# A change to a kernel

A Trainium2 kernel in Tile for eight cores. Each change is traced through the code before it is run; then its result is given, and at the end why.

## The inputs

From the reference program:

~~~python
D_MODEL = 1024
BATCH = 1
SEQ = 256
DEPTH = 2
N_EVEN = (DEPTH + 1) // 2
N_ODD = DEPTH // 2
EPS = 1e-6
GRID_W = 64
MEM_LEN = 256
MEM_HEADS = 4
MEM_HEAD_DIM = 64
MEM_WIDTH = MEM_HEADS * MEM_HEAD_DIM
NA_HEADS = 12
NA_HEAD_DIM = 64
NA_WIDTH = NA_HEADS * NA_HEAD_DIM
NA_WIN_ROWS = 8
NA_WIN_COLS = 16
NA_QBLOCK = 16
NA_BAND = 32
GLA_HEADS = 4
GLA_DK = 96
GLA_DV = 192
GLA_KW = GLA_HEADS * GLA_DK
GLA_VW = GLA_HEADS * GLA_DV
GLA_GATE_RANK = 16
GLA_GATE_NORM = 16.0
GLA_CHUNK = 64
D_FF = 2816
N_EXPERTS = 8
TOP_K = 2
D_FF_EXPERT = 3584
MOE_BLOCK = 256
MIX_WIDTH = NA_WIDTH + MEM_WIDTH
EVEN_IN = 3 * NA_WIDTH + MEM_WIDTH
ODD_IN = 2 * GLA_KW + 2 * GLA_VW + 2 * GLA_GATE_RANK + MEM_WIDTH
kernel_name = "hybrid_natten_gla_moe_encoder"
_drawn_inputs = setup_float32
def setup_float32(seed: int = 0) -> dict:
    key = jax.random.key(0)
    ks = iter(jax.random.split(key, 32))
    D = D_MODEL
    def nrm(shape, scale):
        return scale * jax.random.normal(next(ks), shape, jnp.float32)
    def gain(shape):
        return 1.0 + nrm(shape, 0.02)
    return {
        "x": nrm((BATCH, SEQ, D), 1.0),
        "mem": nrm((BATCH, MEM_LEN, D), 1.0),
        "even_norm1": gain((N_EVEN, D)),
        "even_w_in": nrm((N_EVEN, D, EVEN_IN), D ** -0.5),
        "even_rpb": nrm((N_EVEN, NA_HEADS, 2 * NA_WIN_ROWS - 1, 2 * NA_WIN_COLS - 1), 0.2),
        "even_w_out": nrm((N_EVEN, MIX_WIDTH, D), MIX_WIDTH ** -0.5),
        "even_norm2": gain((N_EVEN, D)),
        "even_w_gate": nrm((N_EVEN, D, D_FF), D ** -0.5),
        "even_w_up": nrm((N_EVEN, D, D_FF), D ** -0.5),
        "even_w_down": nrm((N_EVEN, D_FF, D), D_FF ** -0.5),
        "odd_norm1": gain((N_ODD, D)),
        "odd_w_in": nrm((N_ODD, D, ODD_IN), D ** -0.5),
        "odd_w_gk_fwd": nrm((N_ODD, GLA_GATE_RANK, GLA_KW), GLA_GATE_RANK ** -0.5),
        "odd_b_gk_fwd": nrm((N_ODD, GLA_KW), 0.1),
        "odd_w_gk_bwd": nrm((N_ODD, GLA_GATE_RANK, GLA_KW), GLA_GATE_RANK ** -0.5),
        "odd_b_gk_bwd": nrm((N_ODD, GLA_KW), 0.1),
        "odd_g_norm": gain((N_ODD, GLA_DV)),
        "odd_w_out": nrm((N_ODD, MIX_WIDTH, D), MIX_WIDTH ** -0.5),
        "odd_norm2": gain((N_ODD, D)),
        "odd_w_router": nrm((N_ODD, D, N_EXPERTS), D ** -0.5),
        "odd_w_gate": nrm((N_ODD, N_EXPERTS, D, D_FF_EXPERT), D ** -0.5),
        "odd_w_up": nrm((N_ODD, N_EXPERTS, D, D_FF_EXPERT), D ** -0.5),
        "odd_w_down": nrm((N_ODD, N_EXPERTS, D_FF_EXPERT, D), D_FF_EXPERT ** -0.5),
        "mem_norm": gain((D,)),
        "w_mem_kv": nrm((D, 2 * MEM_WIDTH), D ** -0.5),
        "final_norm": gain((D,)),
    }
def setup_float32(seed=0):
    import zlib
    import numpy as np
    out = dict(_drawn_inputs(seed))
    spreads = {}
    factors = {'even_norm1': 2.964,
     'odd_b_gk_fwd': 17.678,
     'mem_norm': 8.0,
     'final_norm': 21.973,
     'even_norm2': 5.982,
     'odd_w_gk_fwd': 7.024,
     'odd_w_gk_bwd': 8.0,
     'odd_b_gk_bwd': 8.0,
     'odd_g_norm': 59.508,
     'odd_norm2': 8.0,
     'odd_norm1': 2.762}
    for name, (base, spread) in spreads.items():
        noise = np.random.default_rng([zlib.crc32(name.encode()), seed]).standard_normal(out[name].shape)
        drawn = base * np.exp(spread * noise) if base else spread * noise
        out[name] = __import__('jax').numpy.asarray(drawn.astype(out[name].dtype))
    for name, factor in factors.items():
        out[name] = (out[name] * factor).astype(out[name].dtype)
    return out
def setup_inputs():
    return {k: jnp.asarray(v).astype(jnp.bfloat16) for k, v in setup_float32(0).items()}
~~~

## The kernel

This version passes the check below. Parts that the changes do not touch are left out, as marked.

~~~python
from concourse import mybir
import concourse.bass as bass
import numpy as np
A = mybir.AluOpType
F = mybir.ActivationFunctionType
AX = mybir.AxisListType
bf = mybir.dt.bfloat16
f32 = mybir.dt.float32
i32 = mybir.dt.int32
hp = mybir.dt.float16
ALL = ("core_a", "core_b", "hbm")
GROUPS = [list(range(8))]
EPS = 1e-6
NB = 88
OVER = 84
def input_shard_spec():
    return {
        "odd_w_gate": (None, ALL, None, None),
        "odd_w_up": (None, ALL, None, None),
        "odd_w_down": (None, ALL, None, None),
        "even_w_gate": (None, None, ALL),
        "even_w_up": (None, None, ALL),
        "even_w_down": (None, ALL, None),
        "even_w_out": (None, None, ALL),
        "odd_w_out": (None, None, ALL),
    }
def _const_table():
# ... lines 28 to 37 left out
    for k, v in parts.items():
        offs[k] = (o, o + v.shape[1])
        o += v.shape[1]
        cols.append(v)
    return np.concatenate(cols, 1).astype(np.float32), offs
def kernel(tc, ins, outs):
    nc = tc.nc
    V, S, T, G, SP = nc.vector, nc.scalar, nc.tensor, nc.gpsimd, nc.sync
# ... lines 46 to 48 left out
    ds = bass.ds
    ET = mybir.EngineType
# ... lines 51 to 53 left out
    with es:
        P = es.enter_context(tc.sbuf_pool(name="persist", bufs=1))
        pp = es.enter_context(tc.psum_pool(name="ps", bufs=1))
        def bank(dt=f32):
            n = 512 if dt == f32 else 1024
            return pp.tile([128, n], dt, name="b", tag="b", bufs=8)
        wg = P.tile([128, 8, 3584], bf, name="wg")
        wu = P.tile([128, 8, 3584], bf, name="wu")
        cst = P.tile([128, table.shape[1]], bf, name="cst")
        tri = P.tile([128, 960], bf, name="tri")
        C = {k: cst[:, a:b] for k, (a, b) in offs.items()}
        C |= dict(below=tri[:, 0:64], fwd=tri[:, 64:192], tf=tri[:, 192:576], tb=tri[:, 576:960])
        rows = P.tile([128, 1], f32, name="rows")
        ident = C["ident"]
        identh = P.tile([128, 128], hp, name="identh")
        idf = P.tile([128, 128], f32, name="idf")
        onesh = P.tile([128, 1], hp, name="onesh")
        ones16 = P.tile([128, 128], bf, name="ones16")
        ones = P.tile([128, 1], bf, name="ones")
        iota = P.tile([128, 256], bf, name="iota")
        epsc = P.tile([128, 1], f32, name="epsc")
# ... lines 75 to 80 left out
        def triangles():
            lo, hi = slice(0, 64), slice(64, 128)
            def put(dst, part, cols, op, val):
                G.tensor_scalar(dst, iota[part, cols], rows[part], val, op0=op, op1=A.mult)
            tf, tb, fwd, below, every = C["tf"], C["tb"], C["fwd"], C["below"], slice(0, 128)
            put(tf[:, 0:128], every, every, A.is_lt, 1 / 16)
            put(tf[:, 256:384], every, every, A.is_ge, 1 / 16)
            put(tb[:, 0:128], every, every, A.is_le, 1 / 16)
            put(tb[:, 256:384], every, every, A.is_gt, 1 / 16)
            for m, v in ((tf[:, 128:256], 0.0), (tb[:, 128:256], 0.0), (fwd, 1.0)):
                G.memset(m, v)
            put(tf[hi, 192:256], hi, hi, A.is_ge, 1 / 16)
            put(tf[lo, 128:192], lo, lo, A.is_lt, -1 / 16)
            put(tb[lo, 128:192], lo, lo, A.is_le, 1 / 16)
            put(tb[hi, 192:256], hi, hi, A.is_gt, -1 / 16)
            for h in (lo, hi):
                put(fwd[h, h], h, h, A.is_ge, 1.0)
                put(below[h], h, h, A.is_lt, 1.0)
        EXP_LN, EXP_TANH = "natural_log_exp_and_others", "exp_and_others"
        def small(n, name, dt=f32):
            return P.tile([128, n], dt, name=name)
        def rsqrt(ss, n, mul, name, keep=False):
            x = small(n, name + "x")
            y = small(n, name + "y")
            V.tensor_scalar(x[:], ss, mul, EPS, op0=A.mult, op1=A.add)
            G.tensor_tensor(y[:], x[:], mhalf[:, 0:n], op=A.pow)
            return x if keep else None, y
        mhalf = small(2, "mhalf")
        G.memset(mhalf[:], -0.5)
        def rsqrt_act(ss, mul, name):
            x, y = small(2, name + "x"), small(2, name + "y")
            S.activation(x[:], ss, F.Ln, bias=epsc[:], scale=mul)
            S.activation(y[:], x[:], F.Exp, scale=-0.5)
            return y
        def exchange(dst, src, pattern, kind="repeat", pre=(), then=()):
            with tc.collective(replica_groups=GROUPS, shared_outs=[dst], sems=1) as cc:
                (recv,) = cc.sems
                shake = next(i for i in reversed(nc.cur_bb.bb.instructions) if "RemoteDMA" in type(i).__name__)
                with tc.issue_after(shake):
                    for d, _ in pre:
                        G.memset(gate_of(d), 0.0)
                inc = cc.remote_dma_broadcast_einops(dst, src, remote_sem=recv, **{kind: pattern})
                for d, _ in then:
                    tc.keep_in_program_order(G.memset(gate_of(d), 0.0))
                cc.wait_inc(recv, inc, acquire=[dst])
            load(pre)
            load(then)
        wgs = ins["odd_w_gate"][0, 0].rearrange("(k p) n -> p k n", p=128)
        wus = ins["odd_w_up"][0, 0].rearrange("(k p) n -> p k n", p=128)
        quarters = []
        for c in range(7):
            for t_, s_ in ((wg, wgs), (wu, wus)):
                for o in (c * 512, c * 512 + 256):
                    quarters += [(t_, s_, o, 0), (t_, s_, o, 4)]
        def gate_of(d):
            return d[0:1, 0, 0:1] if len(d.shape) == 3 else d[0:1, 0:1]
        def take(n):
            items = []
            while n > 0:
                t_, s_, o, k = quarters.pop(0)
                e = 4
                n -= 1
                if k == 0 and n > 0:
                    quarters.pop(0)
                    n -= 1
                    e = 8
                items.append((t_[:, k:k + e, o:o + 256], s_[:, k:k + e, o:o + 256]))
            return items
        def load(items):
            for d, s_ in items:
                SP.dma_start(out=d, in_=s_)
        Ectx = contextlib.ExitStack()
        E = Ectx.enter_context(tc.sbuf_pool(name="early", bufs=1))
        E1ctx = contextlib.ExitStack()
        E1 = E1ctx.enter_context(tc.sbuf_pool(name="stage1", bufs=1))
        ordered.enter_context(tc.manual_schedule(engines={ET.PE, ET.DVE, ET.Activation, ET.SP}))
        x = ins["x"]
        mem = ins["mem"]
        x_sb = E1.tile([128, 2, 1024], bf, name="x_sb")
        SP.dma_start(out=x_sb[:, 0, :], in_=x[0, 0:128, :])
        zz = E1.tile([128, 512], bf, name="zz")
        V.memset(zz[:], 0.0)
        SP.dma_start(out=x_sb[:, 1, :], in_=x[0, 128:256, :])
        SP.dma_start(out=cst[:], in_=ctab[:, :])
        mem_sb = E1.tile([128, 2, 1024], bf, name="mem_sb")
        pid = SP.partition_id()
        jj = SP.snap(pid // 2)
        hf = SP.snap(pid % 2)
        pidv = V.partition_id()
        hfv = V.snap(pidv % 2)
        pidp = T.partition_id()
        hfp = T.snap(pidp % 2)
        graw = E1.tile([40, 128], bf, name="graw")
        S.dma_start(out=graw[0:8, :], in_=ins["even_norm1"][0].rearrange("(k p) -> k p", p=128))
        S.preload_act_table_set(EXP_LN)
        S.dma_start(out=graw[32:40, :], in_=ins["mem_norm"].rearrange("(k p) -> k p", p=128))
        for i, n in enumerate(["even_norm2", "odd_norm1", "odd_norm2"]):
            S.dma_start(out=graw[8 + i * 8:16 + i * 8, :], in_=ins[n][0].rearrange("(k p) -> k p", p=128))
        wkv = E1.tile([128, 8, 128], bf, name="wkv")
        wmv = ins["w_mem_kv"].rearrange("(k p) n -> p k n", p=128)
        w1 = wu[:, :, 2752:3584]
        win = ins["even_w_in"][0].rearrange("(k p) n -> p k n", p=128)
        SP.dma_start(out=w1[:, :, 0:256], in_=win[:, :, ds(jj * 192, 256)])
        SP.dma_start(out=w1[:, :, 256:512], in_=win[:, :, ds(jj * 192 + 768, 256)])
        for t in range(2):
            SP.dma_start(out=mem_sb[:, t, :], in_=mem[0, t * 128:(t + 1) * 128, :])
        SP.dma_start(out=w1[:, :, 768:832], in_=win[:, :, ds(jj * 64 + 2304, 64)])
        rawb = E1.tile([128, 3, 157], bf, name="rawb")
        bias = E1.tile([128, 3, 4, 64], bf, name="bias")
        rpb = ins["even_rpb"]
        pidg = G.partition_id()
        jjg, hfg = G.snap(pidg // 2), G.snap(pidg % 2)
        for qr in range(2):
            off = (jjg * 45 + 7 - hfg * 2 - qr) * 31 - 48
            G.dma_start(out=rawb[qr * 64:(qr + 1) * 64], in_=bass.AP(rpb, off, [[1, 64], [465, 3], [1, 157]]))
        SP.dma_start(out=wkv[:, :, 0:64], in_=wmv[:, :, ds(jj * 64, 64)])
        SP.dma_start(out=wkv[:, :, 64:128], in_=wmv[:, :, ds(jj * 64 + 256, 64)])
        SP.dma_start(out=w1[:, :, 512:768], in_=win[:, :, ds(jj * 192 + 1536, 256)])
        wo1 = E.tile([128, 4, 2, 128], bf, name="wo1")
        w_o = ins["even_w_out"][0]
        SP.dma_start(out=wo1[:, :, 0, :], in_=w_o[0:768, :].rearrange("(j r) n -> r j n", j=4)[0:128])
        SP.dma_start(out=wo1[0:64, :, 1, :], in_=w_o[0:768, :].rearrange("(j r) n -> r j n", j=4)[128:192])
        SP.dma_start(out=wo1[64:128, :, 1, :], in_=w_o[768:1024, :].rearrange("(j r) n -> r j n", j=4))
        wgu = E.tile([128, 8, 704], bf, name="wgu")
        SP.dma_start(out=wgu[:, :, 0:352], in_=ins["even_w_gate"][0].rearrange("(k p) n -> p k n", p=128))
        SP.dma_start(out=wgu[:, :, 352:704], in_=ins["even_w_up"][0].rearrange("(k p) n -> p k n", p=128))
        wd = E.tile([128, 3, 1024], bf, name="wd")
        wdv = ins["even_w_down"][0]
        down_loads = []
        for i in range(3):
            n = 96 if i == 2 else 128
            down_loads.append((wd[0:n, i, :], wdv[i * 128:i * 128 + n, :]))
        load(take(4))
        wi = E.tile([128, 8, 640], bf, name="wi")
        woin = ins["odd_w_in"][0].rearrange("(k p) n -> p k n", p=128)
        odd0_loads = [(wi[:, :, 96:128], woin[:, :, 2304:2336]), (wi[:, :, 0:96], woin[:, :, ds(jj * 96 + 384, 96)])]
        def load_odd1():
            SP.dma_start(out=wi[:, :, 128:224], in_=woin[:, :, ds(jj * 96, 96)])
            SP.dma_start(out=wi[:, :, 224:288], in_=woin[:, :, ds(jj * 64 + 2336, 64)])
            SP.dma_start(out=wi[:, :, 288:384], in_=woin[:, :, ds(pid * 96 + 1536, 96)])
            SP.dma_start(out=wi[:, :, 384:640], in_=woin[:, :, ds(jj * 192 + 768, 256)])
        wgk = E.tile([128, 192], bf, name="wgk")
        G.memset(wgk[96:128, :], 0.0)
        triangles()
        bgk = E.tile([128, 192], bf, name="bgk")
        gnb = E.tile([128, 96], bf, name="gnb")
        wo2 = E.tile([128, 8, 128], bf, name="wo2")
        w_o2 = ins["odd_w_out"][0]
        wr = P.tile([128, 8], bf, name="wr")
        g4own = P.tile([128, 1], bf, name="g4own")
        gfin = P.tile([128, 128], bf, name="gfin")
        def load_odd2():
            SP.dma_start(out=wgk[96:112, 0:96], in_=ins["odd_w_gk_fwd"][0][:, ds(jj * 96, 96)])
            SP.dma_start(out=wgk[112:128, 96:192], in_=ins["odd_w_gk_bwd"][0][:, ds(jj * 96, 96)])
            SP.dma_start(out=bgk[:, 0:96], in_=ins["odd_b_gk_fwd"][0, ds(jj * 96, 96)].partition_broadcast(128))
            SP.dma_start(out=bgk[:, 96:192], in_=ins["odd_b_gk_bwd"][0, ds(jj * 96, 96)].partition_broadcast(128))
            SP.dma_start(out=gnb[:], in_=ins["odd_g_norm"][0, ds(hf * 96, 96)].partition_broadcast(128))
            SP.dma_start(out=wo2[0:96], in_=w_o2[0:768, :].rearrange("(r p) n -> p r n", p=96))
            SP.dma_start(out=wo2[96:128], in_=w_o2[768:1024, :].rearrange("(r p) n -> p r n", p=32))
            SP.dma_start(out=wr[:], in_=ins["odd_w_router"][0][ds(pid * 128, 128), :])
            SP.dma_start(out=g4own[:], in_=ins["odd_norm2"][0, ds(pid * 128, 128)].unsqueeze(1))
            SP.dma_start(out=gfin[:], in_=ins["final_norm"][ds(pid * 128, 128)].partition_broadcast(128))
        def warm(n, src=tri, b=None):
            b = b or bank()
            for _ in range(n):
                T.matmul(b[:], src[:, 0:128], src[:, 0:512], start=True, stop=True)
        warm(8, zz)
        pg = bank(bf)
        gT = P.tile([128, 40], f32, name="gT")
        T.transpose(pg[:, 0:40], graw[:], ident[0:40, 0:40])
        sx, smm = small(2, "sx"), small(2, "smm")
        ux = E1.tile([128, 2, 1024], hp, name="ux")
        um = E1.tile([128, 2, 1024], hp, name="um")
        S.activation(ux[:, 0, :], x_sb[:, 0, :], F.Square, accum_out=sx[:, 0:1])
        V.tensor_copy(identh[:], ident)
        V.scalar_tensor_tensor(ux[:, 1, :], x_sb[:, 1, :], 1.0, x_sb[:, 1, :], op0=A.mult, op1=A.mult, accum_out=sx[:, 1:2])
        rx = rsqrt_act(sx[:], 1.0 / 1024, "rx")
        for t in range(2):
            V.tensor_scalar(ux[:, t, :], x_sb[:, t, :], rx[:, t:t + 1], None, op0=A.mult)
        V.tensor_copy(gT[:], pg[:, 0:40])
        def transposed(u, gcol, name):
            uT = E1.tile([128, 8, 256], hp, name=name)
            for g in range(4):
                b = bank(hp)
                for t in range(2):
                    for k in range(2):
                        o = k * 256 + t * 128
                        T.transpose(b[:, o:o + 128], u[:, t, (2 * g + k) * 128:(2 * g + k + 1) * 128], identh[:])
                if g % 2 == 0:
                    V.tensor_tensor(uT[:, 2 * g:2 * g + 2, :], b[:, 0:512].rearrange("p (k f) -> p k f", k=2),
                                    gT[:, gcol + 2 * g:gcol + 2 * g + 2].unsqueeze(2).to_broadcast([128, 2, 256]), op=A.mult)
                else:
                    for k in range(2):
                        S.activation(uT[:, 2 * g + k, :], b[:, k * 256:(k + 1) * 256], F.Copy, scale=gT[:, gcol + 2 * g + k:gcol + 2 * g + k + 1])
            return uT
        uT = transposed(ux, 0, "uT")
        warm(5, zz)
        S.activation(um[:, 0, :], mem_sb[:, 0, :], F.Square, accum_out=smm[:, 0:1])
        qT = E1.tile([128, 3, 128], hp, name="qT")
        kT = E1.tile([128, 2, 256], hp, name="kT")
        v1 = E1.tile([128, 2, 192], hp, name="v1")
        kmT = P.tile([64, 256], hp, name="kmT")
        vm = P.tile([128, 2, 64], hp, name="vm")
        vmo = P.tile([128, 2, 32], hp, name="vmo")
        for a_ in range(4):
            V.tensor_tensor(bias[:, :, a_, :], rawb[:, :, 31 * a_:31 * a_ + 64], C["mask"].unsqueeze(1).to_broadcast([128, 3, 64]), op=A.add)
        V.scalar_tensor_tensor(um[:, 1, :], mem_sb[:, 1, :], 1.0, mem_sb[:, 1, :], op0=A.mult, op1=A.mult, accum_out=smm[:, 1:2])
        pq, pk, pk2 = bank(), bank(), bank()
        for k in range(8):
# ... lines 290 to 295 left out
        for t in range(2):
            V.tensor_scalar(um[:, t, :], mem_sb[:, t, :], rm[:, t:t + 1], None, op0=A.mult)
        for k in range(8):
            T.matmul(pk2[0:64, 0:256], w1[:, k, 384:448], uT[:, k, :], start=k == 0, stop=k == 7)
# ... lines 300 to 306 left out
        def score(u):
            lo, ti = LO[u], TI[u]
            o = sc[(0, 1, 0, 2)[u]][:, (0, 0, 256, 0)[u]:(256, 256, 512, 256)[u]]
            if u < 3:
                T.matmul(o, C["anti"], bias[:, u].rearrange("p a k -> p (a k)"), start=True, stop=False)
                T.matmul(o, qT[lo:lo + 64, ti, :], kT[lo:lo + 64, ti, :], start=False, stop=True)
            else:
                T.matmul(o, qT[0:64, 2, :], kmT[:], start=True, stop=True)
        LO, TI = (0, 64, 0, 64), (0, 0, 1, 1)
        nmx, sm, rc = small(4, "nmx"), small(4, "sm"), small(4, "rc")
        Pm = E1.tile([128, 4, 256], hp, name="Pm")
        PT = E1.tile([128, 4, 2, 128], hp, name="PT")
        def soft(u):
            s_ = sc[(0, 1, 0, 2)[u]][:, (0, 0, 256, 0)[u]:(256, 256, 512, 256)[u]]
            V.tensor_reduce(nmx[:, u:u + 1], s_, axis=AX.X, op=A.max, negate=True)
            S.activation(Pm[:, u, :], s_, F.Exp, bias=nmx[:, u:u + 1], scale=1.0, accum_out=sm[:, u:u + 1])
        def norm_p(u):
            V.reciprocal(rc[:, u:u + 1], sm[:, u:u + 1])
            V.tensor_scalar(Pm[:, u, :], Pm[:, u, :], rc[:, u:u + 1], None, op0=A.mult)
        score(0)
        score(1)
        score(2)
        memT = transposed(um, 32, "memT")
        pkm = bank()
        for k in range(8):
            T.matmul(pkm[0:64, 0:256], wkv[:, k, 0:64], memT[:, k, :], start=k == 0, stop=k == 7)
        soft(0)
        V.tensor_copy(kmT[:], pkm[0:64, 0:256])
        pv = bank()
        def values1(t):
            for k in range(8):
                T.matmul(pv[:, t * 192:(t + 1) * 192], uT[:, k, t * 128:(t + 1) * 128], w1[:, k, 512:704], start=k == 0, stop=k == 7)
        values1(0)
        soft(1)
        score(3)
        soft(2)
        soft(3)
        values1(1)
        pvm = bank()
        for t in range(2):
            for k in range(8):
                T.matmul(pvm[:, t * 64:(t + 1) * 64], memT[:, k, t * 128:(t + 1) * 128], wkv[:, k, 64:128], start=k == 0, stop=k == 7)
        S.activation(v1[:].rearrange("p a b -> p (a b)"), pv[:, 0:384], F.Copy)
        S.copy(vm[:].rearrange("p a b -> p (a b)"), pvm[:, 0:128])
        G.tensor_copy(vmo[:], vm[:, :, ds(hfg * 32, 32)])
        ptr = [bank(hp), bank(hp)]
        for u in range(4):
            norm_p(u)
            for kt in range(2):
                o = (u % 2) * 256 + kt * 128
                T.transpose(ptr[u // 2][:, o:o + 128], Pm[:, u, kt * 128:(kt + 1) * 128], identh[:])
            if u % 2:
                (S.copy, V.tensor_copy)[u // 2](PT[:, u - 1:u + 1].rearrange("p u a b -> p (u a b)"), ptr[u // 2][:, 0:512])
        po = bank()
        for u in range(4):
            lo, ti = LO[u], TI[u]
            for kt in range(2):
                lhs = v1[:, kt, u * 64:(u + 1) * 64] if u < 3 else vm[:, kt, :]
                T.matmul(po[lo:lo + 64, ti * 128:(ti + 1) * 128], lhs, PT[:, u, kt, :], start=kt == 0, stop=kt == 1)
        mix1 = E1.tile([128, 256], hp, name="mix1")
        V.tensor_copy(mix1[:], po[:, 0:256])
        ev1 = E.tile([128, 8, 256], hp, name="ev1", tag="ev", bufs=2)
        exchange(ev1[:], mix1[:], "R p f -> S p R f", then=odd0_loads)
        G.tensor_copy(idf[:], ident)
        wguh, wih = (w[:].bitcast(hp) for w in (wgu, wi))
        for k in range(8):
            V.tensor_scalar(wguh[:, k, :], wgu[:, k, :], gT[:, 8 + k:9 + k], None, op0=A.mult)
        warm(6)
        ph = bank()
        for t in range(2):
            T.matmul(ph[:, t * 128:(t + 1) * 128], x_sb[:, t, ds(pidp * 128, 128)], ident, start=t == 0, stop=False)
        for j in range(4):
            for ft in range(2):
                T.matmul(ph[:, 0:256].rearrange("p (t f) -> p t f", t=2), wo1[:, j, ft, :],
                         ev1[:, 2 * j:2 * j + 2, ft * 128:(ft + 1) * 128], start=False, stop=(j == 3 and ft == 1))
        h1 = P.tile([128, 256], f32, name="h1", tag="hA")
        h1b = E.tile([128, 256], hp, name="h1b")
        S.copy(h1b[:], ph[:, 0:256])
        V.tensor_copy(h1[:], ph[:, 0:256])
        ev2 = E.tile([128, 8, 256], hp, name="ev2", tag="ev", bufs=2)
        exchange(ev2[:], h1b[:], "R p f -> S p R f", pre=take(1), then=down_loads)
        load_odd1()
        load_odd2()
        load(take(3))
        warm(8)
        E1ctx.close()
        E2ctx = contextlib.ExitStack()
        E2 = E2ctx.enter_context(tc.sbuf_pool(name="stage2", bufs=1, reuse_waits="tile"))
        S.preload_act_table_set(EXP_TANH)
        def stat_T(ev, name):
            sq = E2.tile([128, 8, 256], hp, name="sqT", tag="big", bufs=2)
            V.tensor_tensor(sq[:, 0:5, :], ev[:, 0:5, :], ev[:, 0:5, :], op=A.mult)
            S.activation(sq[:, 5:8, :], ev[:, 5:8, :], F.Square)
            b = bank()
            for t in range(2):
                for k in range(8):
                    T.matmul(b[:, t:t + 1], sq[:, k, t * 128:(t + 1) * 128], onesh[:], start=k == 0, stop=k == 7)
            return b
        pgt = [bank(), bank()]
        put = [bank(), bank()]
        for k in range(8):
            T.matmul(pgt[0][:, 0:352], ev2[:, k, 0:128], wguh[:, k, 0:352], start=k == 0, stop=k == 7)
        bst2 = stat_T(ev2, "r2")
        _, r2 = rsqrt(bst2[:, 0:2], 2, 1.0 / 1024, "r2")
        for k in range(8):
            T.matmul(put[0][:, 0:352], ev2[:, k, 0:128], wguh[:, k, 352:704], start=k == 0, stop=k == 7)
        for k in range(8):
            T.matmul(pgt[1][:, 0:352], ev2[:, k, 128:256], wguh[:, k, 0:352], start=k == 0, stop=k == 7)
        r2h, r2c = small(2, "r2h"), small(2, "r2c")
        V.tensor_scalar(r2h[:], r2[:], 0.5, None, op0=A.mult)
        V.tensor_tensor(r2c[:], r2h[:], r2[:], op=A.mult)
        hT = E2.tile([128, 3, 256], hp, name="hT")
        ths = [E2.tile([128, 352], f32, name="th", tag="th", bufs=2) for _ in range(2)]
        hids = [E2.tile([128, 352], hp, name="hid", tag="hid", bufs=2) for _ in range(2)]
        def tanh_of(t):
            S.activation(ths[t][:], pgt[t][:, 0:352], F.Tanh, scale=r2h[:, t:t + 1])
        def hid_of(t):
            th = ths[t]
            V.scalar_tensor_tensor(th[:], th[:], 1.0, pgt[t][:, 0:352], op0=A.add, op1=A.mult)
            V.scalar_tensor_tensor(hids[t][:], put[t][:, 0:352], r2c[:, t:t + 1], th[:], op0=A.mult, op1=A.mult)
        tanh_of(0)
        part1 = E2.tile([128, 8, 256], hp, name="part1", tag="big", bufs=2)
        def hidden_T(t):
            b = bank(hp)
            for i in range(3):
                n = 96 if i == 2 else 128
                T.transpose(b[0:n, i * 128:(i + 1) * 128], hids[t][:, i * 128:i * 128 + n], identh[:])
            cp = (S.copy, V.tensor_copy)[t]
            cp(hT[:, 0:2, t * 128:(t + 1) * 128], b[:, 0:256].rearrange("p (a f) -> p a f", a=2))
            cp(hT[0:96, 2, t * 128:(t + 1) * 128], b[0:96, 256:384])
        def put1(ks):
            for k in ks:
                T.matmul(put[1][:, 0:352], ev2[:, k, 128:256], wguh[:, k, 352:704], start=k == 0, stop=k == 7)
        def down1(t):
            for h in range(2):
                b = bank()
                for f in range(4):
                    for i in range(3):
                        kk = 96 if i == 2 else 128
                        T.matmul(b[:, f * 128:(f + 1) * 128], wd[0:kk, i, (4 * h + f) * 128:(4 * h + f + 1) * 128], hT[0:kk, i, t * 128:(t + 1) * 128], start=i == 0, stop=i == 2)
                (S.copy, V.tensor_copy)[h](part1[:, 4 * h:4 * h + 4, t * 128:(t + 1) * 128], b[:].rearrange("p (a f) -> p a f", a=4))
# ... lines 448 to 456 left out
        for k in range(8):
            V.tensor_scalar(wih[:, k, :], wi[:, k, :], gT[:, 16 + k:17 + k], None, op0=A.mult)
        S.preload_act_table_set(EXP_LN)
        rcv1 = E2.tile([128, 8, 256], hp, name="rcv1", tag="big", bufs=2)
        exchange(rcv1[:], part1[:], "R p S f -> S p R f", kind="rearrange", then=take(2))
        warm(7)
        h2 = P.tile([128, 256], f32, name="h2")
        h2b = E2.tile([128, 256], hp, name="h2b")
# ... lines 465 to 469 left out
        ev4 = E.tile([128, 8, 256], hp, name="ev4", tag="ev", bufs=2)
        exchange(ev4[:], h2b[:], "R p f -> S p R f", pre=take(1), then=take(19))
        warm(14)
        pkz = bank()
        for k in range(8):
            T.matmul(pkz[:, 0:256], wih[:, k, 0:128], ev4[:, k, :], start=k == 0, stop=k == 7)
        zT = E2.tile([128, 256], hp, name="zT")
        kT2 = E2.tile([96, 256], hp, name="kT2")
        qT2 = E2.tile([96, 256], hp, name="qT2")
# ... lines 479 to 481 left out
        def memory_q(ks):
            for k in ks:
                T.matmul(pqm[0:64, 0:256], wih[:, k, 224:288], ev4[:, k, :], start=k == 0, stop=k == 7)
        memory_q(range(4))
        for t in range(2):
            T.matmul(pz2[:, t * 192:(t + 1) * 192], zT[96:128, t * 128:(t + 1) * 128], wgk[96:128, :], start=True, stop=True)
        memory_q(range(4, 8))
        r3 = rsqrt_act(bst[:, 0:2], 1.0 / 1024, "r3")
# ... lines 490 to 495 left out
        def values(t):
            for k in range(8):
                T.matmul(pv2[:, t * 192:(t + 1) * 192], ev4[:, k, t * 128:(t + 1) * 128], wih[:, k, 384:576], start=k == 0, stop=k == 7)
        z = E2.tile([128, 2, 192], f32, name="z")
        az = E2.tile([128, 2, 192], f32, name="az")
        for t in range(2):
            V.scalar_tensor_tensor(z[:, t, :], pz2[:, t * 192:(t + 1) * 192], r3[:, t:t + 1], bgk[:], op0=A.mult, op1=A.add)
            S.activation(az[:, t, :], z[:, t, :], F.Abs)
        S.activation(az[:], az[:], F.Exp, scale=-1.0)
# ... lines 505 to 508 left out
        qmT = E2.tile([64, 256], hp, name="qmT")
        V.tensor_copy(qmT[:], pqm[0:64, 0:256])
        nm2, sm2, rc2 = small(2, "nm2"), small(2, "sm2"), small(2, "rc2")
        P2 = E2.tile([128, 2, 256], hp, name="P2")
        PT2 = E2.tile([128, 2, 256], hp, name="PT2")
        V.tensor_scalar(qT2[:], pq3[0:96, 0:256], 96.0 ** -0.5, None, op0=A.mult)
        lg = E2.tile([128, 2, 192], hp, name="lg")
        for t in range(2):
            V.scalar_tensor_tensor(lg[:, t, :], z[:, t, :], 0.0, az[:, t, :], op0=A.min, op1=A.subtract)
        tg = E2.tile([128, 2, 96], f32, name="tg")
        sg = E2.tile([128, 2, 96], f32, name="sg")
        gg = E2.tile([128, 2, 96], f32, name="gg")
# ... lines 521 to 537 left out
        for d in range(2):
            a = E2.tile([96, 512], bf, name="ep%d" % d)
            b = E2.tile([96, 256], bf, name="em%d" % d)
# ... lines 541 to 546 left out
        v2 = E2.tile([128, 2, 192], hp, name="v2")
# ... lines 548 to 550 left out
        for d in range(2):
# ... lines 552 to 559 left out
            for c in range(4):
                r0, st, k0 = (c % 2) * 64, c // 2, c * 64
                o = pX[r0:r0 + 64, st * 256 + k0:st * 256 + k0 + 64] if d == 0 else pY[r0:r0 + 64, st * 64:st * 64 + 64]
                T.matmul(o, b[:, k0:k0 + 64], a[:, 128 + k0:192 + k0], start=True, stop=True)
            for c in range(2):
# ... lines 565 to 567 left out
            if d == 0:
                T.matmul(pX[:, 128:256], a[:, 0:128], a[:, 384:512], start=True, stop=True)
            else:
                T.matmul(pX[:, 256:384], a[:, 384:512], a[:, 0:128], start=True, stop=True)
        for t in range(2):
            V.tensor_scalar(sg[:, t, :], pB[:, t * 96:(t + 1) * 96], r3[:, t:t + 1], -80.0, op0=A.mult, op1=A.max)
        AT = E2.tile([128, 768], bf, name="AT")
        YT = E2.tile([128, 2, 64], bf, name="YT")
# ... lines 576 to 579 left out
        for a_ in range(2):
            V.tensor_tensor(AT[:, a_ * 384:a_ * 384 + 128], pX[:, a_ * 384:a_ * 384 + 128], C["fwd"], op=A.mult)
        V.tensor_tensor(YT[:], pY[:, 0:128].rearrange("p (a b) -> p a b", a=2), C["below"].unsqueeze(1).to_broadcast([128, 2, 64]), op=A.mult)
        pt = bank(hp)
        for t in range(2):
            for kt in range(2):
                T.transpose(pt[:, t * 256 + kt * 128:t * 256 + (kt + 1) * 128], P2[:, t, kt * 128:(kt + 1) * 128], identh[:])
        po2 = [bank(), bank()]
        warm(2, b=po2[0])
        for t in range(2):
            for s in range(2):
                T.matmul(po2[t][:, 0:192], AT[:, s * 256 + t * 128:s * 256 + (t + 1) * 128], v2[:, s, :], start=s == 0, stop=False)
            for h in range(2):
                r = slice(h * 64, h * 64 + 64)
                T.matmul(po2[t][r, 0:192], YT[r, t, :], v2[r, t, :], start=False, stop=True)
        V.tensor_copy(PT2[:].rearrange("p a b -> p (a b)"), pt[:, 0:512])
        V.reciprocal(rc2[:], sm2[:])
        V.tensor_tensor(gg[:], tg[:], sg[:], op=A.mult)
        V.tensor_tensor(gg[:], gg[:], gnb[:].unsqueeze(1).to_broadcast([128, 2, 96]), op=A.mult)
        pom = bank()
        for t in range(2):
            for kt in range(2):
                T.matmul(pom[:, t * 32:(t + 1) * 32], PT2[:, t, kt * 128:(kt + 1) * 128], vmo[:, kt, :], start=kt == 0, stop=kt == 1)
        so, xo2, ro = small(2, "so"), small(2, "xo2"), small(2, "ro")
        junk = E2.tile([128, 192], bf, name="junk", tag="junk", bufs=2)
        for t in range(2):
            S.activation(junk[:], po2[t][:, 0:192], F.Square, accum_out=so[:, t:t + 1])
        V.scalar_tensor_tensor(xo2[:], so[:], 1.0 / 192, ex3[:], op0=A.mult, op1=A.add)
        S.activation(xo2[:], xo2[:], F.Ln)
        S.activation(ro[:], xo2[:], F.Exp, scale=-0.5)
        mix2 = E2.tile([128, 2, 128], bf, name="mix2")
        for t in range(2):
            V.tensor_scalar(mix2[:, t, 96:128], pom[:, t * 32:(t + 1) * 32], rc2[:, t:t + 1], None, op0=A.mult)
        pm = bank(bf)
        pT3 = bank()
        warm(3, b=pT3)
        for t in range(2):
            V.scalar_tensor_tensor(mix2[:, t, 0:96], po2[t][:, ds(hfv * 96, 96)], ro[:, t:t + 1], gg[:, t, :], op0=A.mult, op1=A.mult)
            T.transpose(pm[:, t * 128:(t + 1) * 128], mix2[:, t, :], ident)
        mixT = E2.tile([128, 256], bf, name="mixT")
        V.tensor_copy(mixT[:], pm[:, 0:256])
        ev5 = E.tile([128, 8, 256], bf, name="ev5", tag="ev", bufs=2)
        exchange(ev5[:], mixT[:], "R p f -> S p R f", pre=take(1), then=take(3))
        wrs = P.tile([128, 8], f32, name="wrs")
        V.tensor_scalar(wrs[:], wr[:], g4own[:], None, op0=A.mult)
        warm(8, b=pT3)
        for c in range(8):
            T.matmul(pT3[:, 0:256], wo2[:, c, :], ev5[:, c, :], start=c == 0, stop=c == 7)
        h3T = P.tile([128, 256], f32, name="h3T", tag="hA")
        V.tensor_tensor(h3T[:], pT3[:, 0:256], h2[:], op=A.add)
        ph3 = bank()
        for t in range(2):
            T.transpose(ph3[:, t * 128:(t + 1) * 128], h3T[:, t * 128:(t + 1) * 128], idf[:])
        h3 = P.tile([128, 2, 128], f32, name="h3")
        PAY = 128 + 18
        pay = P.tile([128, PAY], f32, name="pay")
        sq3 = P.tile([128, 256], bf, name="sq3")
        S.activation(sq3[:], h3T[:], F.Square)
        S.copy(pay[:, 0:128].bitcast(hp), ph3[:, 0:256])
        plg = bank()
        for t in range(2):
            T.matmul(plg[:, t * 8:(t + 1) * 8], h3T[:, t * 128:(t + 1) * 128], wrs[:, 0:8], start=True, stop=True)
        for t in range(2):
            T.matmul(plg[:, 16 + t:17 + t], sq3[:, t * 128:(t + 1) * 128], ones[:, 0:1], start=True, stop=True)
        V.tensor_copy(pay[:, 128:PAY], plg[:, 0:18])
        V.tensor_copy(h3[:].rearrange("p a b -> p (a b)"), ph3[:, 0:256])
        junk3 = P.tile([128, 128], bf, name="junk3")
        E2ctx.close()
        Ectx.close()
        Lp = es.enter_context(tc.sbuf_pool(name="late", bufs=1, reuse_waits="tile"))
        ev6 = Lp.tile([128, 8, PAY], f32, name="ev6", tag="ev6")
        exchange(ev6[:], pay[:], "R p f -> S p R f", pre=take(1), then=take(len(quarters)))
        warm(15)
        wdn = Lp.tile([128, 28, 1024], bf, name="wdn")
        wds = ins["odd_w_down"][0, 0].rearrange("(m p) n -> p m n", p=128)
        for c in range(7):
            for o, n in ((0, 2), (2, 2)) if c < 6 else ((0, 2), (2, 1), (3, 1)):
                SP.dma_start(out=wdn[:, c * 4 + o:c * 4 + o + n, :], in_=wds[:, c * 4 + o:c * 4 + o + n, :])
        fs = small(18, "fs")
# ... lines 659 to 663 left out
        for t in range(2):
            V.max(m8[:, t * 8:(t + 1) * 8], fs[:, t * 8:(t + 1) * 8])
        V.tensor_copy(le[:].unsqueeze(2), fs[:, 0:16].rearrange("p (t e) -> p t e", t=2)[:, :, ds(pidv, 1)])
        selb = small(2, "selb", bf)
        V.tensor_tensor(selb[:], le[:], mv[:, :, 1], op=A.is_ge)
        SU = C["tb"][:, 256:384]
# ... lines 670 to 684 left out
        Gm = Lp.tile([128, 2, 256], hp, name="Gm")
        def gather_onehot(o, n):
            for t in range(2):
                V.tensor_scalar(Gm[:, t, o:o + n], iota[:, o:o + n], pos[:, t:t + 1], selr[:, t:t + 1], op0=A.is_equal, op1=A.mult)
# ... lines 689 to 692 left out
        Gw = Lp.tile([128, 2, 256], bf, name="Gw")
# ... lines 694 to 708 left out
        over = Lp.tile([128, 2, 1024], bf, name="over")
        G.memset(over[:], 0.0)
        XT = Lp.tile([128, 8, 88], bf, name="XT", tag="XT")
        hidE = Lp.tile([128, 28, 88], bf, name="hidE", tag="hidE")
        yT = Lp.tile([128, 8, 88], bf, name="yT")
        y = Lp.tile([88, 1024], bf, name="y")
        GwT = Lp.tile([88, 256], bf, name="GwT")
        def gather(Gm, o, n, XT):
            for h in range(2):
                b = bank()
                bv = b[:, 0:4 * n].rearrange("p (s c) -> p s c", s=4)
                for s in range(4):
                    for t in range(2):
                        T.matmul(bv[:, s, :], hv[:, t, h * 4 + s, :], Gm[:, t, o:o + n], start=t == 0, stop=t == 1)
                V.tensor_tensor(XT[:, h * 4:(h + 1) * 4, 0:n], bv, gT[:, 24 + h * 4:28 + h * 4].unsqueeze(2).to_broadcast([128, 4, n]), op=A.mult)
        def gate_up(n, c, XT, hidE):
            bg, bu = bank(), bank()
            gv = bg[:, 0:4 * n].rearrange("p (s c) -> p s c", s=4)
            uv = bu[:, 0:4 * n].rearrange("p (s c) -> p s c", s=4)
            for ks in ((range(4), range(4, 8)) if c == 0 else (range(8),)):
                for w, v_ in ((wg, gv), (wu, uv)):
                    for m in range(4):
# ... lines 731 to 733 left out
            th = Lp.tile([128, 4, 88], f32, name="the", tag="the", bufs=2)
# ... lines 735 to 737 left out
        def scatter_T(Gw, o, n, GwT):
            pgw = bank(bf)
            for t in range(2):
                T.transpose(pgw[0:n, t * 128:(t + 1) * 128], Gw[:, t, o:o + n], ident)
            S.copy(GwT[0:n, :], pgw[0:n, 0:256])
        def down(n, c, bd, hidE):
            for q in range(2):
                for f in range(8):
                    bv = bd[f // 4][:, (f % 4) * n:(f % 4 + 1) * n]
                    for m in (2 * q, 2 * q + 1):
                        T.matmul(bv, wdn[:, c * 4 + m, f * 128:(f + 1) * 128], hidE[:, c * 4 + m, 0:n],
                                 start=c == 0 and m == 0 and f % 4 == 0, stop=c == 5 and m == 3 and f % 4 == 3)
        def tokens_first(n, bd, yb, yT, last=False):
            for h in range(2):
                (V.tensor_copy, S.copy)[h](yT[:, h * 4:(h + 1) * 4, 0:n], bd[h][:, 0:4 * n].rearrange("p (s c) -> p s c", s=4))
            for h in range(2):
                for s in range(4):
                    T.matmul(yb[h][0:n, s * 128:(s + 1) * 128], yT[:, h * 4 + s, 0:n], ident, start=last and s == 0, stop=last and s == 3)
        def down_rows(n, yb, ms, hidE):
            for m in ms:
                for h in range(2):
                    T.matmul(yb[h][0:n, :], hidE[:, m, 0:n], wdn[:, m, h * 512:(h + 1) * 512], start=m == 24, stop=m == 27)
        def over_passes(n):
            X2 = Lp.tile([128, 8, 88], bf, name="X2", tag="XT")
            h2_ = Lp.tile([128, 28, 88], bf, name="hidO", tag="ob")
            Gs, Gws = yT[:, 0:2, :].bitcast(hp), yT[:, 2:4, :]
            tho = Lp.tile([128, 4, 88], f32, name="tho", tag="the", bufs=2)
            th, zero = tho[:, 0, 0:n], tho[:, 2, :].bitcast(bf)[:, 0:128]
            with tc.For_i(0, cv - NB, n) as o:
# ... lines 767 to 770 left out
                with tc.For_i(0, 28) as m:
# ... lines 772 to 776 left out
                    V.scalar_tensor_tensor(th, th, 1.0, gu[:, 0:n], op0=A.add, op1=A.mult)
                    V.scalar_tensor_tensor(h2_[:, ds(m, 1), 0:n], gu[:, n:2 * n].unsqueeze(1), 0.5, th.unsqueeze(1), op0=A.mult, op1=A.mult)
                scatter_T(Gws, 0, n, GwT)
                bd = [bank(), bank()]
# ... lines 781 to 806 left out
        part = Lp.tile([128, 2, 8, 128], bf, name="part", tag="ob")
# ... lines 808 to 821 left out
        for h in range(2):
            for t in range(2):
                T.matmul(comb[h][t][:], GwT[0:NB, t * 128:(t + 1) * 128], y[0:NB, h * 512:(h + 1) * 512], start=t == 1, stop=True)
                dst = part[:, t, h * 4:(h + 1) * 4, :].rearrange("p a b -> p (a b)")
                if t == 0:
                    S.copy(dst, comb[h][t][:])
                else:
                    V.tensor_tensor(dst, comb[h][t][:], over[:, t, h * 512:(h + 1) * 512], op=A.add)
        rcv = Lp.tile([128, 8, 2, 128], bf, name="rcv", tag="hidE")
        exchange(rcv[:], part[:], "R p t S f -> S p R t f", kind="rearrange")
        h4 = [bank(), bank()]
        for t in range(2):
# ... lines 834 to 841 left out
        for t in range(2):
            V.tensor_tensor(pb[:, t], h4[t][:, 0:128], gfin[:], op=A.mult)
            S.activation(junk3[:], h4[t][:, 0:128], F.Square, accum_out=pf2[:, t:t + 1])
        ev8 = Lp.tile([128, 8, 130], f32, name="ev8", tag="ev6")
        exchange(ev8[:], pay2, "R p f -> S p R f")
        fs2 = small(2, "fs2")
        V.tensor_reduce(fs2[:], ev8[:, :, 128:130].rearrange("p r f -> p f r"), axis=AX.X, op=A.add)
        rF = rsqrt_act(fs2[:], 1.0 / 1024, "rF")
        ob = Lp.tile([128, 2, 8, 128], bf, name="ob", tag="ob")
# ... lines 851 to 857 left out
~~~

## The check

Each version is built for the chip and then run in the instruction-level simulator with its race detector on. The run must end, and the outputs must be finite and agree with the reference within bounds. A version can fail by a data race, a semaphore race, a deadlock, NaN or inf, wrong values, a read of memory that it has not written, or a refusal by the build. The simulator fills memory that was never written with NaN and refuses most reads of bytes that still belong to an earlier tile. Tile gives a tile its slot at its first write; tiles of one tag take their slots in the order in which the code first writes them, while other ready work may be reordered; a deadlock over slots is found when the kernel is built.

## Change 1, to the kernel above

~~~diff
--- before.py
+++ after.py
@@ -163,6 +163,8 @@
         SP.dma_start(out=x_sb[:, 1, :], in_=x[0, 128:256, :])
         SP.dma_start(out=cst[:], in_=ctab[:, :])
         mem_sb = E1.tile([128, 2, 1024], bf, name="mem_sb")
+        for t in range(2):
+            SP.dma_start(out=mem_sb[:, t, :], in_=mem[0, t * 128:(t + 1) * 128, :])
         pid = SP.partition_id()
         jj = SP.snap(pid // 2)
         hf = SP.snap(pid % 2)
@@ -182,8 +184,6 @@
         win = ins["even_w_in"][0].rearrange("(k p) n -> p k n", p=128)
         SP.dma_start(out=w1[:, :, 0:256], in_=win[:, :, ds(jj * 192, 256)])
         SP.dma_start(out=w1[:, :, 256:512], in_=win[:, :, ds(jj * 192 + 768, 256)])
-        for t in range(2):
-            SP.dma_start(out=mem_sb[:, t, :], in_=mem[0, t * 128:(t + 1) * 128, :])
         SP.dma_start(out=w1[:, :, 768:832], in_=win[:, :, ds(jj * 64 + 2304, 64)])
         rawb = E1.tile([128, 3, 157], bf, name="rawb")
         bias = E1.tile([128, 3, 4, 64], bf, name="bias")
@@ -198,9 +198,8 @@
         SP.dma_start(out=w1[:, :, 512:768], in_=win[:, :, ds(jj * 192 + 1536, 256)])
         wo1 = E.tile([128, 4, 2, 128], bf, name="wo1")
         w_o = ins["even_w_out"][0]
-        SP.dma_start(out=wo1[:, :, 0, :], in_=w_o[0:768, :].rearrange("(j r) n -> r j n", j=4)[0:128])
-        SP.dma_start(out=wo1[0:64, :, 1, :], in_=w_o[0:768, :].rearrange("(j r) n -> r j n", j=4)[128:192])
-        SP.dma_start(out=wo1[64:128, :, 1, :], in_=w_o[768:1024, :].rearrange("(j r) n -> r j n", j=4))
+        for r, p in ((0, 96), (768, 32)):
+            SP.dma_start(out=wo1[r // 8:r // 8 + p], in_=w_o[r:r + 8 * p, :].rearrange("(j p f) n -> p j f n", j=4, f=2))
         wgu = E.tile([128, 8, 704], bf, name="wgu")
         SP.dma_start(out=wgu[:, :, 0:352], in_=ins["even_w_gate"][0].rearrange("(k p) n -> p k n", p=128))
         SP.dma_start(out=wgu[:, :, 352:704], in_=ins["even_w_up"][0].rearrange("(k p) n -> p k n", p=128))
@@ -214,11 +213,6 @@
         wi = E.tile([128, 8, 640], bf, name="wi")
         woin = ins["odd_w_in"][0].rearrange("(k p) n -> p k n", p=128)
         odd0_loads = [(wi[:, :, 96:128], woin[:, :, 2304:2336]), (wi[:, :, 0:96], woin[:, :, ds(jj * 96 + 384, 96)])]
-        def load_odd1():
-            SP.dma_start(out=wi[:, :, 128:224], in_=woin[:, :, ds(jj * 96, 96)])
-            SP.dma_start(out=wi[:, :, 224:288], in_=woin[:, :, ds(jj * 64 + 2336, 64)])
-            SP.dma_start(out=wi[:, :, 288:384], in_=woin[:, :, ds(pid * 96 + 1536, 96)])
-            SP.dma_start(out=wi[:, :, 384:640], in_=woin[:, :, ds(jj * 192 + 768, 256)])
         wgk = E.tile([128, 192], bf, name="wgk")
         G.memset(wgk[96:128, :], 0.0)
         triangles()
@@ -229,17 +223,28 @@
         wr = P.tile([128, 8], bf, name="wr")
         g4own = P.tile([128, 1], bf, name="g4own")
         gfin = P.tile([128, 128], bf, name="gfin")
-        def load_odd2():
-            SP.dma_start(out=wgk[96:112, 0:96], in_=ins["odd_w_gk_fwd"][0][:, ds(jj * 96, 96)])
-            SP.dma_start(out=wgk[112:128, 96:192], in_=ins["odd_w_gk_bwd"][0][:, ds(jj * 96, 96)])
-            SP.dma_start(out=bgk[:, 0:96], in_=ins["odd_b_gk_fwd"][0, ds(jj * 96, 96)].partition_broadcast(128))
-            SP.dma_start(out=bgk[:, 96:192], in_=ins["odd_b_gk_bwd"][0, ds(jj * 96, 96)].partition_broadcast(128))
-            SP.dma_start(out=gnb[:], in_=ins["odd_g_norm"][0, ds(hf * 96, 96)].partition_broadcast(128))
-            SP.dma_start(out=wo2[0:96], in_=w_o2[0:768, :].rearrange("(r p) n -> p r n", p=96))
-            SP.dma_start(out=wo2[96:128], in_=w_o2[768:1024, :].rearrange("(r p) n -> p r n", p=32))
-            SP.dma_start(out=wr[:], in_=ins["odd_w_router"][0][ds(pid * 128, 128), :])
-            SP.dma_start(out=g4own[:], in_=ins["odd_norm2"][0, ds(pid * 128, 128)].unsqueeze(1))
-            SP.dma_start(out=gfin[:], in_=ins["final_norm"][ds(pid * 128, 128)].partition_broadcast(128))
+        def load_odd():
+            def bc(src, n, i):
+                return ins[src][0, ds(i * n, n)].partition_broadcast(128)
+            rest = take(4)
+            load([
+                (wi[:, :, 128:224], woin[:, :, ds(jj * 96, 96)]),
+                (wgk[96:112, 0:96], ins["odd_w_gk_fwd"][0][:, ds(jj * 96, 96)]),
+                (wi[:, :, 224:288], woin[:, :, ds(jj * 64 + 2336, 64)]),
+                (wgk[112:128, 96:192], ins["odd_w_gk_bwd"][0][:, ds(jj * 96, 96)]),
+                (wi[:, :, 288:384], woin[:, :, ds(pid * 96 + 1536, 96)]),
+                (bgk[:, 0:96], bc("odd_b_gk_fwd", 96, jj)),
+                (wi[:, :, 384:640], woin[:, :, ds(jj * 192 + 768, 256)]),
+                (bgk[:, 96:192], bc("odd_b_gk_bwd", 96, jj)),
+                (wo2[0:96], w_o2[0:768, :].rearrange("(r p) n -> p r n", p=96)),
+                (gnb[:], bc("odd_g_norm", 96, hf)),
+                (wo2[96:128], w_o2[768:1024, :].rearrange("(r p) n -> p r n", p=32)),
+                (wr[:], ins["odd_w_router"][0][ds(pid * 128, 128), :]),
+                rest[0],
+                (g4own[:], ins["odd_norm2"][0, ds(pid * 128, 128)].unsqueeze(1)),
+                rest[1],
+                (gfin[:], ins["final_norm"][ds(pid * 128, 128)].partition_broadcast(128)),
+            ])
         def warm(n, src=tri, b=None):
             b = b or bank()
             for _ in range(n):
@@ -359,10 +364,11 @@
                 (S.copy, V.tensor_copy)[u // 2](PT[:, u - 1:u + 1].rearrange("p u a b -> p (u a b)"), ptr[u // 2][:, 0:512])
         po = bank()
         for u in range(4):
-            lo, ti = LO[u], TI[u]
-            for kt in range(2):
-                lhs = v1[:, kt, u * 64:(u + 1) * 64] if u < 3 else vm[:, kt, :]
-                T.matmul(po[lo:lo + 64, ti * 128:(ti + 1) * 128], lhs, PT[:, u, kt, :], start=kt == 0, stop=kt == 1)
+            for f in range(2):
+                for kt in range(2):
+                    lhs = v1[:, kt, u * 64:(u + 1) * 64] if u < 3 else vm[:, kt, :]
+                    T.matmul(po[u * 32:(u + 1) * 32, f * 128:(f + 1) * 128], lhs.rearrange("p (d f) -> p f d", f=2)[:, f, :], PT[:, u, kt, :],
+                             start=kt == 0, stop=kt == 1)
         mix1 = E1.tile([128, 256], hp, name="mix1")
         V.tensor_copy(mix1[:], po[:, 0:256])
         ev1 = E.tile([128, 8, 256], hp, name="ev1", tag="ev", bufs=2)
@@ -385,9 +391,7 @@
         V.tensor_copy(h1[:], ph[:, 0:256])
         ev2 = E.tile([128, 8, 256], hp, name="ev2", tag="ev", bufs=2)
         exchange(ev2[:], h1b[:], "R p f -> S p R f", pre=take(1), then=down_loads)
-        load_odd1()
-        load_odd2()
-        load(take(3))
+        load_odd()
         warm(8)
         E1ctx.close()
         E2ctx = contextlib.ExitStack()
@@ -619,7 +623,7 @@
         mixT = E2.tile([128, 256], bf, name="mixT")
         V.tensor_copy(mixT[:], pm[:, 0:256])
         ev5 = E.tile([128, 8, 256], bf, name="ev5", tag="ev", bufs=2)
-        exchange(ev5[:], mixT[:], "R p f -> S p R f", pre=take(1), then=take(3))
+        exchange(ev5[:], mixT[:], "R p f -> S p R f", pre=take(1), then=take(4))
         wrs = P.tile([128, 8], f32, name="wrs")
         V.tensor_scalar(wrs[:], wr[:], g4own[:], None, op0=A.mult)
         warm(8, b=pT3)
~~~

### Trace

1. The hunks in order.
 - `mem_sb`: its two loads move up, directly behind the `cst` load and ahead of `pid`.
 - The old place of those two loads is emptied.
 - `wo1`: three loads become two, with partitions 0:96 and 96:128 in a `(j p f)` order.
 - `load_odd1` is removed.
 - `load_odd2` becomes `load_odd`, with `rest = take(4)` and a list of 16 loads that names `rest[0]` and `rest[1]`.
 - `po`: eight matmuls with M=64 become sixteen with M=32, at partitions `u*32` and columns `f*128`.
 - The three calls behind the `ev2` exchange become `load_odd()`, so `take(3)` becomes `take(4)`.
 - The `ev5` exchange has `then=take(4)` in place of `take(3)`.

2. `mem_sb`. `SP.dma_start(out=mem_sb[:, t, :], ...)` stands directly after the tile's creation. The source `mem[0, t*128:(t+1)*128, :]` is [128, 1024] and needs no register. The readers are `S.activation(um[:, 0, :], mem_sb[:, 0, :], ...)` and the later vector operations, all further down. Tile creates the data waits. `E1` has bufs=1 and the tile has its own name, so no slot is shared. This closes.

3. `wo1` shapes. For (0, 96) the destination is `wo1[0:96]`, [96, 4, 2, 128], and the source is `w_o[0:768]` with j=4, f=2, so p = 768/8 = 96. For (768, 32), `r // 8` is 96, the destination is `wo1[96:128]`, and the source is `w_o[768:1024]` with p = 256/8 = 32. All 128 partitions and both f slots are written. On the SBUF side the partition comes from dim 0 alone, as the Trainium skill's SBUF page requires. Source row for NA: j*192 + 2p + f.

4. Does `po` produce that same order? Column d of `lhs.rearrange("p (d f) -> p f d", f=2)[:, f, :]` is element 2d + f of head u. It lands on partition u*32 + d. For u < 3 the feature within the group is u*64 + 2d + f = 2(u*32 + d) + f, which equals 2p + f. For u=3, partition 96 + d holds memory feature 2d + f, which is the row in `wo1[96:128]`. The receiving matmul pairs `wo1[:, j, ft, :]` with `ev1[:, 2*j:2*j+2, ft*128:(ft+1)*128]`, so ft plays f. The orders agree.

5. Are the new matmuls legal? The stationary is [128, 32] fp16 with step 2, starting 2 bytes off when f=1, which is a multiple of the element size. The output starts at partitions 0, 32, 64, 96 with 32 partitions, the column tiles that the Trainium skill's TensorE page allows. The free size is 128 fp32 columns. Contraction is over all 128 partitions, so no second row tile is used.

6. Does `start` damage a neighbour in the bank? For u=0: f=0,kt=0 starts, f=0,kt=1 adds, then f=1,kt=0 starts again in the same quadrant. The Trainium skill's PSUM page says that a first matmul clears bits, not data, over bank and written quadrants. The f=0 group has ended by then, so columns 0:128 keep their sums. A middle trip, u=2, touches quadrant 2 only; the last, u=3, quadrant 3. The sixteen matmuls cover 4 quadrants by 256 columns, all that `V.tensor_copy(mix1[:], po[:, 0:256])` reads. This closes.

7. `load_odd` against the removed loads. Four `wi` loads (128:224, 224:288, 288:384, 384:640) are all present. Both `wgk` loads, both `bgk`, `gnb`, both `wo2`, `wr`, `g4own` and `gfin` are present: 14 in all. `bc("odd_b_gk_fwd", 96, jj)` gives `ds(jj*96, 96)`, and `bc("odd_g_norm", 96, hf)` gives `ds(hf*96, 96)`, both as before. 14 plus two from `rest` is 16. The remaining question is whether `take(4)` gives exactly two items.

8. `take` by hand. `quarters` has 7 × 2 × 2 × 2 = 56 entries; even index is k=0, odd is k=4. The early `load(take(4))` pops 0 with 1 (e=8) and 2 with 3 (e=8): `wg` columns 0:512. The `ev1` exchange uses `odd0_loads` and pops nothing. The `ev2` exchange's `pre=take(1)` pops 4 alone, since n is 0 after it: `wu[:, 0:4, 0:256]`.

9. Then `rest = take(4)` begins at odd index 5. Pop 5: k=4, e=4, n=3, item 0 is `wu[:, 4:8, 0:256]`. Pop 6: k=0 and n=2, so 7 is popped too, n=1, item 1 is `wu[:, 0:8, 256:512]`. Pop 8: k=0, n=0, e=4, item 2 is `wg[:, 0:4, 512:768]`. `rest` has three items. The list loads only `rest[0]` and `rest[1]`; `rest[2]` is dropped. The old `take(3)` gave two items, 5 and 6–7, and both were loaded.

10. Does a later call restore index 8? `quarters.pop(0)` removed it. `take(2)` at `rcv1` pops 9, `wg[:, 4:8, 512:768]`, then 10. At `ev4`, `take(1)` pops 11 and `take(19)` pops 12 to 30. At `ev5`, `take(1)` pops 31 and the new `take(4)` pops 32 to 35. At `ev6`, `take(1)` pops 36 and `take(len(quarters))` pops the last 19, 37 to 55. Every index but 8 reaches `load`, and none is repeated.

11. Does anything else write `wg[:, 0:4, 512:768]`? `w1` lies in `wu[:, :, 2752:3584]`. `gate_of` memsets touch one element of items in `pre` and `then`, and `rest[2]` is in neither. No printed line writes those 256 columns for k 0 to 3. `wg` is its own tile in the persistent pool with one buffer.

12. Is the hole read? `gate_up` goes through `for w, v_ in ((wg, gv), (wu, uv))` with all eight k and m 0 to 3; its matmul line is left out. `hidE` has 28 blocks of 128, so all 3584 columns of `wg` are needed; blocks 4 and 5 (c=1, m=0,1) are columns 512:768. On any schedule the gate matmul for these blocks meets bytes that nothing wrote, filled with NaN by the simulator.

13. Weighing: the relayout of `wo1` and `po` is consistent, and the moved loads are sound. The dropped third item is certain on every schedule and on every core. No race or deadlock follows from the shorter load list. The forecast is a read of never-written weight bytes in the expert gate matmul.

Verdict before the run: it reads memory that it has not written, or goes out of bounds (chance of passing: 3 in 100).

### Result

The version read memory that it had not written, or went out of bounds.

~~~text
concourse.bass_interp.WorkerFailure: Worker process crashed during simulation: 1 (exit code 1), 2 (exit code 1), 3 (exit code 1), 4 (exit code 1), 5 (exit code 1), 6 (exit code 1), 7 (exit code 1), 8 (exit code 1)
Worker 1 raised RuntimeError: Attempt to read data for sbuf tensor wg_100 (id: 6) accessed memory that's uninitialized
(The other workers' errors are in this exception's `raised`, and on stderr.)
~~~

## Trying a fix

Steps 8 to 12 found this fault. The message's `wg_100` is the tile `wg`, reported by worker 1, with workers 1 to 8 all stopped. `rest[2]`, `wg[:, 0:4, 512:768]`, is popped and never loaded. A repair can put that third item in the load list, which keeps the change's new quarter counts.

~~~diff
--- before.py
+++ after.py
@@ -245,4 +245,5 @@
                 rest[1],
                 (gfin[:], ins["final_norm"][ds(pid * 128, 128)].partition_broadcast(128)),
+                rest[2],
             ])
         def warm(n, src=tri, b=None):
~~~

With `rest[2]` loaded, all 56 quarters reach `load` exactly once, so no hole is left in `wg` or `wu`. The list has 17 loads, and the extra one writes a persistent tile that needs no new space. The remaining risk is a second fault behind the first: the output values were never compared, so the new `wo1` and `po` order rests on the arithmetic of steps 3 to 6, which agrees. Chance of passing: 94 in 100.

The patched version passed the check.

The run confirms that the added `rest[2]` load fills the hole and that the values agree with the reference; the patched version was not run on a chip. It cures the fault: missing weights are now written, and nothing of the change is given up. The `wo1` and `po` relayout and the moved `mem_sb` loads passed together with it; no run tested any of them alone. No printed line shows another place to mend.

## Why change 1 failed

`take` merges two quarters into one item only when it meets an even entry (`k == 0`) with count left, so for an even count, such as the 4 here, the number of items depends on the parity of the entry it starts from. The passing kernel was protected because `load(take(3))` loaded whatever came back; `load_odd` picks items by fixed index. On a chip, by the code, the expert's gate product would use whatever those SBUF bytes held (not run).

The trace in hindsight. Steps 8 to 10 decided it, by counting `take(4)` from odd entry 5 and following the later pops. Recounted, they hold, through 36 at `ev6` and the 19 entries 37 to 55. Step 12 rested on the left-out matmul line of `gate_up`; the message confirms that `wg` was read unwritten, though it prints no columns. The patched version keeps the `wo1` and `po` relayout and the moved `mem_sb` loads, so steps 2 to 6 are borne out in the simulator. The trace named no second fault, and the passing run showed none.

To carry over. When the result of a helper that pops a shared list is picked apart by fixed indices, and the count passed to it or the position it starts from changes, run the helper from the list's current position and check that every returned item is used.
